# A change to a kernel

A Trainium2 kernel in raw Bass. Each change is traced through the code before it is run; then its result is given, and at the end why.

## The inputs

From the reference program:

~~~python
D_MODEL = 1024
BATCH = 1
SEQ = 512
DEPTH = 2
CHUNK = 64
N_MIXERS = 4
GROUP_W = D_MODEL // N_MIXERS
RET_HEADS = 4
RET_DIM = GROUP_W // RET_HEADS
SWA_Q_HEADS = 4
SWA_KV_HEADS = 2
SWA_DIM = GROUP_W // SWA_Q_HEADS
SWA_WINDOW = 128
SWA_PREV_CHUNKS = SWA_WINDOW // CHUNK - 1
MLA_HEADS = 4
MLA_NOPE = GROUP_W // MLA_HEADS
MLA_ROPE = MLA_NOPE // 2
MLA_V = GROUP_W // MLA_HEADS
MLA_Q_RANK = 3 * GROUP_W // 4
MLA_KV_RANK = GROUP_W // 2
QBLOCK = 128
S5_GROUP_CH = 16
S5_GROUPS = GROUP_W // S5_GROUP_CH
S5_STATE = 64
XA_HEADS = 4
XA_DIM = D_MODEL // XA_HEADS
MEM_TOKENS = 256
PEER_HEADS = 8
PEER_NKEYS = 128
PEER_EXPERTS = PEER_NKEYS * PEER_NKEYS
PEER_TOPK = 16
PEER_HALF = 128
PEER_BLOCK = 128
ROPE_THETA = 10000.0
EPS = 1e-6
NEG = -1e30
RET_COLS = 4 * RET_HEADS * RET_DIM
SWA_COLS = SWA_Q_HEADS * SWA_DIM + 2 * SWA_KV_HEADS * SWA_DIM
MLA_COLS = MLA_Q_RANK + MLA_KV_RANK + MLA_ROPE
S5_COLS = GROUP_W
N_IN = RET_COLS + SWA_COLS + MLA_COLS + S5_COLS
~~~

The reference program's inputs, by name, type and shape:

~~~text
x: float32 [1, 512, 1024]
mem: float32 [1, 256, 1024]
positions: int32 [1, 512]
g_mix: float32 [2, 1024]
w_in: float32 [2, 1024, 2144]
swa_sinks: float32 [2, 4]
swa_gq: float32 [2, 64]
swa_gk: float32 [2, 64]
mla_g_cq: float32 [2, 192]
mla_g_ckv: float32 [2, 128]
mla_w_uq: float32 [2, 192, 384]
mla_w_ukv: float32 [2, 128, 512]
mla_gq: float32 [2, 96]
mla_gk: float32 [2, 96]
s5_a_re: float32 [2, 16, 64]
s5_a_im: float32 [2, 16, 64]
s5_log_dt: float32 [2, 16]
s5_b_re: float32 [2, 16, 64, 16]
s5_b_im: float32 [2, 16, 64, 16]
s5_c_re: float32 [2, 16, 16, 64]
s5_c_im: float32 [2, 16, 16, 64]
s5_d: float32 [2, 256]
s5_w_glu: float32 [2, 256, 512]
g_out: float32 [2, 1024]
w_out: float32 [2, 1024, 1024]
g_xa: float32 [2, 1024]
g_mem: float32 [2, 1024]
xa_wq: float32 [2, 1024, 1024]
xa_wk: float32 [2, 1024, 1024]
xa_wv: float32 [2, 1024, 1024]
xa_wo: float32 [2, 1024, 1024]
xa_gq: float32 [2, 256]
xa_gk: float32 [2, 256]
g_ffn: float32 [2, 1024]
peer_wq: float32 [2, 1024, 2048]
peer_keys: float32 [2, 8, 2, 128, 128]
peer_u: float32 [2, 16384, 1024]
peer_v: float32 [2, 16384, 1024]
~~~

## The kernel

This version passes the check below. Parts that the changes do not touch are left out, as marked.

~~~python
import math
import numpy as np
import concourse.bass as bass
from concourse import mybir
from contextlib import ExitStack
F32 = mybir.dt.float32
I32 = mybir.dt.int32
U32 = mybir.dt.uint32
F32R = mybir.dt.float32r
ALU = mybir.AluOpType
ACT = mybir.ActivationFunctionType
AX = mybir.AxisListType
P = 128
DM = 1024
SEQ = 512
DEPTH = 2
CHUNK = 64
GW = 256
KT = DM // P
TT = SEQ // P
HD = 64
NH = 4
MEM = 256
MT = MEM // P
Q_RANK, KV_RANK, ROPE = 192, 128, 32
MD = HD + ROPE
XD = 256
PH, TOPK, NKEY = 8, 16, 128
EPS = 1e-6
NEG = -1e30
TWO_PI = 2 * math.pi
ALIGN = 256
# ... lines 33 to 35 left out
Z_TOK = 1888
GATE_GROUP = 4
Z_BLOCKS = [(0, 512), (512, 512), (1024, 512), (1536, 352)]
class Prepared:
    SIZE = TT * (Q_RANK + KV_RANK) + TT * 8 * HD + 2 * TT * 8 * (HD // 2)
    def __init__(self, store):
        self.xn = store[:, 0:TT * DM].rearrange("p (t d) -> p t d", t=TT)
        self.g = store[:, TT * DM:(TT + 1) * DM]
        at = 0
        def take(*shape):
            nonlocal at
            n = math.prod(shape)
            v = store[:, at:at + n]
            at += n
            return v
        self.lat = take(TT, Q_RANK + KV_RANK).rearrange("p (t d) -> p t d", t=TT)
        self.rot = take(TT, 8, HD).rearrange("p (t h d) -> p t h d", t=TT, h=8)
        self.t1, self.t2 = (take(TT, 8, HD // 2).rearrange("p (t h d) -> p t h d", t=TT, h=8) for n in range(2))
class Tally:
    def __init__(self):
        self.n = 0
    def one(self):
        self.n += 1
        return 1
# ... lines 60 to 64 left out
class Shared:
    def __init__(self, nc, i):
        self.nc, self.i = nc, i
        self.layer = None
    def at(self, name, ahead=0):
        v = self.i[name][bass.ds(self.layer + ahead, 1)]
        axes = " ".join("abcde"[:len(v.shape) - 1])
        rest = axes[2:]
        return v.rearrange(f"o {axes} -> (o a) {rest}") if rest else v.rearrange("o a -> (o a)")
# ... lines 74 to 115 left out
def norm_scalar(e, tiles, junk, ss, ms, squares_ready, to_root, rooted, loads=()):
# ... lines 117 to 127 left out
def norm_vector(e, done, tl, tiles, gains, xn, ss, ms, rs, squares_ready, to_root, rooted, rows_ready, loads=()):
    for t in range(len(tiles) + 1):
        if t < len(tiles):
            e.wait_ge(squares_ready, t + 1)
            e.tensor_scalar(ms[:, t:t + 1], ss[:, t:t + 1], 1.0 / DM, EPS, ALU.mult, ALU.add).then_inc(to_root, 1)
        if t:
# ... lines 134 to 137 left out
            e.wait_ge(rooted, t)
            e.reciprocal(rs[:, at], ms[:, at]).then_inc(done, tl.one())
# ... lines 140 to 163 stand in the diff
        e.wait_ge(freed[owners[n - 8]], owners[:n - 7].count(owners[n - 8]))
def transpose_job(e, dst, srcs, ident, pe_jobs):
    for k, s in enumerate(srcs):
# ... lines 167 to 180 left out
def tile_quarter(a, t, half):
# ... lines 182 to 190 stand in the diff
        self.loaded = sems[3:3 + self.RAW]
    def load(self, e):
        self.load_some(e, 0, KT * len(self.blocks))
    def load_some(self, e, lo, hi):
        for i in range(lo, hi):
            rows, col, width, _, _ = self.blocks[i // KT]
            if i >= self.RAW:
                e.wait_ge(self.split, i - self.RAW + 1)
            e.dma_start(self.raw[:, i % self.RAW, 0:width], rows[:, i % KT, col:col + width]).then_inc(self.loaded[i % self.RAW], 16)
    def round_first(self, e, pe_jobs):
        self.round_block(e, 0, pe_jobs, 0, self.SPLIT)
    def round_block(self, e, b, pe_jobs, lo=0, hi=KT):
# ... lines 203 to 218 left out
    def multiply(self, e, b, high, low, columns, owners, freed, pe_jobs, ready=None):
# ... lines 220 to 242 left out
class Unit:
    def __init__(self, scores, nk, scale, mask, sink, values, width, out, turned):
        self.scores, self.nk, self.scale, self.mask, self.sink = scores, nk, scale, mask, sink
        self.values, self.width, self.out, self.turned = values, width, out, turned
RING = 3
# ... lines 248 to 282 left out
def attend_vector(e, k, units, base, owners, done, tl, pe_jobs, vector_freed, s_ring, m, negm, sums, rsum, esink,
                  s_ready, p_ready, sink_ready):
    for s in range(len(units) + O_LAG):
        if s < len(units):
# ... lines 287 to 291 left out
            src, dst = k.bank[n % 8][:, 0:w], s_ring[:, s % RING, 0:w]
# ... lines 293 to 318 left out
def attend_scalar(e, k, units, base, pe_jobs, scalar_freed, s_ring, p_ring, pt_ring, negm, sums, esink,
                  s_ready, p_ready, sink_ready):
    for s in range(len(units) + T_LAG):
        if s < len(units):
# ... lines 323 to 329 left out
            e.activation(p_ring[:, s % RING, 0:w], s_ring[:, s % RING, 0:w], ACT.Exp, bias=negm[:, s:s + 1],
                         accum_out=sums[:, s:s + 1]).then_inc(p_ready, 1)
        old = s - T_LAG
        if old >= 0:
# ... lines 334 to 337 left out
            w = u.nk * P
# ... lines 339 to 345 stand in the diff
    freed = {"V": vector_freed, "A": scalar_freed}
    blocks = Z_BLOCKS + [(Z_TOK, GW)]
# ... lines 348 to 354 stand in the diff
                                                            ("are", "aim", "dt", "adt", "th", "red", "cred", "den", "nr", "t1", "t2"))
        nzr, nzi = (k.sb("s5_" + n, [P, 8], ctx=c, filled=False) for n in ("nzr", "nzi"))
        ti = k.sb("s5_ti", [P, 8], I32, ctx=c, filled=False)
        pw = k.sb("s5_pw", [P, 4, 8], ctx=c, filled=False)
        q1, q2 = (y[:, 2 * n:2 * n + 2, :, :].rearrange("p t m d -> p (t m) d") for n in range(2))
        with nc.Block() as block:
            @block.sync
            def _(e):
# ... lines 363 to 367 left out
                stream.load_some(e, stream.RAW, KT * len(blocks))
# ... lines 369 to 375 stand in the diff
                e.wait_ge(par_loaded, 48)
# ... lines 377 to 391 left out
            @block.vector
# ... lines 393 to 400 stand in the diff
                e.tensor_tensor(adt[:, :], are[:, :], dt[:, :], ALU.mult).then_inc(adt_ready, 1)
# ... lines 402 to 496 left out
def s5_scan(k, z, uT, y, s5, pre):
# ... lines 498 to 500 left out
    with ExitStack() as c:
# ... lines 502 to 510 left out
        with nc.Block() as block:
# ... lines 512 to 539 left out
            def _(e):
# ... lines 541 to 574 left out
                cc, ss = bcast(k.cos[:, :, :], 2, 8), bcast(k.sin[:, :, :], 2, 8)
# ... lines 576 to 605 left out
            def _(e):
                for t in range(TT):
                    e.activation(sig[:, t, 0:Q_RANK], z[:, t, C_CQ:C_CKV], ACT.Square, accum_out=lst[:, t:t + 1]).then_inc(lat_squared, 1)
                    e.activation(yg[:, t // 2, t % 2 * KV_RANK:(t % 2 + 1) * KV_RANK], z[:, t, C_CKV:C_KR], ACT.Square,
                                 accum_out=lst[:, TT + t:TT + t + 1]).then_inc(lat_squared, 1)
# ... lines 611 to 613 left out
                for t in range(TT):
                    e.activation(pre.lat[:, t, 0:Q_RANK], z[:, t, C_CQ:C_CKV], ACT.Copy, scale=lrs[:, t:t + 1]).then_inc(lat_made, 1)
                    e.activation(pre.lat[:, t, Q_RANK:], z[:, t, C_CKV:C_KR], ACT.Copy, scale=lrs[:, TT + t:TT + t + 1]).then_inc(lat_made, 1)
# ... lines 617 to 619 left out
                for t in range(TT):
# ... lines 621 to 632 stand in the diff
    widths = [SEQ - P * j for j in range(TT)]
    starts = [sum(widths[:j]) for j in range(TT)]
    NW, HALF = 6, ROPE // 2
    with ExitStack() as c:
        def sb(name, shape, dt=F32):
# ... lines 638 to 644 stand in the diff
        turned = sb("turned", [P, 2 * NH, SEQ])
        rT = mT = turned
# ... lines 647 to 653 stand in the diff
        qr = sb("qr", [P, TT, NW, HD])
# ... lines 655 to 684 left out
        def turn_heads(e, done, tl, x, turns):
            x1, x2 = x[:, :, :, HD:HD + HALF], x[:, :, :, HD + HALF:MD]
            cc, ss = (bcast(f[:, :, :].rearrange("p t (d two) -> p t d two", two=2)[:, :, :, 0], 2, NH) for f in (k.cos, k.sin))
# ... lines 688 to 692 left out
        with nc.Block() as block:
            @block.sync
            def _(e):
# ... lines 696 to 701 left out
                e.dma_start(wukv[:, :], k.at("mla_w_ukv")).then_inc(w_loaded, 16)
# ... lines 703 to 708 stand in the diff
                e.memset(turned[HD:P, :, :], 0.0).then_inc(zeroed, 1)
# ... lines 710 to 713 left out
                e.wait_ge(win_squared, 1)
# ... lines 715 to 729 left out
            def _(e):
                tl = Tally()
                done = vec
                def settle():
                    e.wait_ge(done, tl.n)
# ... lines 735 to 741 left out
                for n, (r, col) in enumerate(((P, 0), (HD, 1), (P, 0))):
                    e.wait_ge(pe_jobs, n + 1)
                    gain = (gcq if n < 2 else gckv)[0:r, col:col + 1]
# ... lines 745 to 797 left out
                e.tensor_reduce(var[:, :], sq[:, :, :], AX.X, ALU.add).then_inc(done, tl.one())
                settle()
                e.tensor_scalar(var[:, :], var[:, :], 1.0 / HD, EPS, ALU.mult, ALU.add).then_inc(to_root, 1)
                e.wait_ge(rooted, 3)
                e.reciprocal(rs[:, :], var[:, :]).then_inc(done, tl.one())
                settle()
                e.tensor_tensor(sq[:, :, :], cen[:, :, :], bcast(rs[:, :], 2, HD), ALU.mult).then_inc(done, tl.one())
# ... lines 805 to 812 stand in the diff
                        some = slice(column(kind, t, heads[0]), column(kind, t, heads[-1]) + 1)
# ... lines 814 to 844 left out
            def _(e):
# ... lines 846 to 856 left out
                for n in range(J_UP, J_RS):
                    e.wait_ge(pe_jobs, n + 1)
                    t = (n - J_UP) // 2
                    if (n - J_UP) % 2 == 0:
                        src = k.bank[n % 8][:, 0:NH * MD].rearrange("p (h d) -> p h d", h=NH)
                        e.activation(mq[:, t, :, :], src, ACT.Copy)
                        e.activation(kf[:, t, :, :], src, ACT.Square).then_inc(scalar_freed, 1)
                    else:
                        e.activation(kv[:, t, :], k.bank[n % 8][:, :], ACT.Copy)
                        src = k.bank[n % 8][:, :].rearrange("p (h two d) -> p h two d", two=2, h=NH)[:, :, 0, :]
# ... lines 867 to 906 left out
            def _(e):
# ... lines 908 to 945 left out
                for n in range(J_FULL, base):
# ... lines 947 to 950 left out
                    src = mq if h < NH else kf
# ... lines 952 to 995 left out
def mix_cross(k, y, memory, ffn_gain, ffn_stream):
    nc = k.nc
# ... lines 998 to 1003 stand in the diff
    freed = {"V": vector_freed, "A": scalar_freed}
    G = TT * 4
    def v_freed(n):
        return owners[:n + 1].count("V")
    def a_freed(n):
        return owners[:n + 1].count("A")
    with ExitStack() as c:
# ... lines 1011 to 1023 stand in the diff
        kT = flat[:, MT * DM:].rearrange("p (h a n) -> p h a n", h=NH, a=2)
        qT = xn[:, 0:TT, :].rearrange("p t (a n) -> p (t a) n", a=2)
        yn = xn[:, 0:TT, :].rearrange("p t (m d) -> p (t m) d", m=4)
# ... lines 1027 to 1037 left out
        turn = len(owners)
# ... lines 1039 to 1055 stand in the diff
                    e.dma_start(dst[:, :], k.at(name)).then_inc(gains_loaded, 16)
                stream.load_some(e, stream.RAW, KT * len(stream.blocks))
                e.dma_start(ffn_gain[:, :], k.at("g_ffn")).then_inc(k.ffn_gain_loaded, 16)
                ffn_stream.load_some(e, 0, ffn_stream.RAW)
            @block.gpsimd
            def _(e):
                e.wait_ge(stream.split, KT * O0)
# ... lines 1063 to 1066 left out
            def _(e):
                def y_squares(lo, hi):
                    for n in range(lo, hi):
                        e.activation(y_junk[:, n, :], yv[:, n, :], ACT.Square, accum_out=yss[:, n:n + 1]).then_inc(y_squared, 1)
                def copies(dst, first, some, half):
                    for t in some:
# ... lines 1073 to 1088 stand in the diff
                copies(k_tok, K_FIRST, range(MT), 0)
                stream.round_block(e, O0, pe_jobs, 0, stream.SPLIT)
                copies(k_tok, K_FIRST + MT, range(MT), 1)
# ... lines 1092 to 1095 left out
                e.activation(st[:, 16:24], st[:, 16:24], ACT.Sqrt).then_inc(head_rooted, 1)
# ... lines 1097 to 1118 left out
                e.activation(st[:, 0:16], st[:, 0:16], ACT.Sqrt).then_inc(head_rooted, 1)
# ... lines 1120 to 1123 left out
                for n in range(8):
                    high_part(e, turn + n, k, quarter(hh, n % 4, n // 4), pe_jobs, highs)
# ... lines 1126 to 1132 stand in the diff
                done = vec
# ... lines 1134 to 1140 left out
                def add_to_x(first, half):
                    for t in range(TT):
# ... lines 1143 to 1145 left out
                        e.tensor_tensor(xs, xs, k.bank[n % 8][:, :], ALU.add).then_inc(vector_freed, 1)
                def head_squares(tok, t, half, at):
                    e.wait_ge(done, tl.n)
                    some = tok[:, t, half * 512:(half + 1) * 512]
                    e.tensor_tensor(xn[:, TT, 0:512], some, some, ALU.mult).then_inc(done, tl.one())
                    e.wait_ge(done, tl.n)
                    e.tensor_reduce(st[:, at + NH * t + 2 * half:at + NH * t + 2 * half + 2],
                                    xn[:, TT, 0:512].rearrange("p (h d) -> p h d", h=2), AX.X, ALU.add).then_inc(done, tl.one())
# ... lines 1154 to 1160 stand in the diff
                                           op0=ALU.mult, op1=ALU.subtract).then_inc(mem_low, 1)
# ... lines 1162 to 1164 left out
                e.tensor_scalar(yms[:, :], yss[:, :], 1.0 / GW, EPS, ALU.mult, ALU.add).then_inc(y_to_root, 1)
                stream.low_block(e, K1, 3, 4)
                e.wait_ge(y_rooted, 1)
                e.reciprocal(yrs[:, :], yms[:, :]).then_inc(done, tl.one())
# ... lines 1169 to 1195 left out
                for half in range(2):
# ... lines 1197 to 1202 left out
                    for n in range(4):
                        e.wait_ge(pe_jobs, first + n + 1)
                        e.tensor_scalar(qT[:, 4 * half + n, :], k.bank[(first + n) % 8][:, :], gq[:, n % 2:n % 2 + 1], None, ALU.mult)\
                         .then_inc(vector_freed, 1)
                e.wait_ge(head_rooted, 2)
                e.reciprocal(qr[:, 0:NH * TT], st[:, 0:NH * TT]).then_inc(done, tl.one())
# ... lines 1209 to 1211 left out
                attend_vector(e, k, units, base, owners, done, tl, pe_jobs, vector_freed, s_ring, m, negm, sums, rsum,
                              esink, s_ready, p_ready, sink_ready)
# ... lines 1214 to 1219 stand in the diff
                    stream.multiply(e, b, high, low, False, owners, freed, pe_jobs, ready)
                def turned(first):
                    return {0: (vector_freed, v_freed(first + 3)), 4: (vector_freed, v_freed(first + 7))}
# ... lines 1223 to 1258 left out
                for n in range(8):
# ... lines 1260 to 1263 left out
                    e.wait_ge(vector_freed, v_freed(last))
# ... lines 1265 to 1269 left out
def ffn_blocks(k):
    wq = k.at("peer_wq").rearrange("(k p) n -> p k n", p=P)
# ... lines 1272 to 1278 stand in the diff
    owners = ["V"] * 8 + ["A"] * 32
    freed = {"V": vector_freed, "A": scalar_freed}
    HH = 2 * PH
# ... lines 1282 to 1289 stand in the diff
            @block.sync
            def _(e):
                stream.load_some(e, stream.RAW, KT * len(stream.blocks))
                e.dma_start(keys[:, :, :], k.at("peer_keys")).then_inc(k_loaded, 16)
# ... lines 1294 to 1297 left out
                    e.dma_start(scores[t], s_all[:, t, :, :]).then_inc(s_stored, 16)
# ... lines 1299 to 1305 stand in the diff
                for n in range(8, 40):
# ... lines 1307 to 1319 left out
                e.activation(k.pair[3][:, :], xn[:, 0, :], ACT.Copy).then_inc(h_kept, 1)
                e.wait_ge(h_kept, 1)
# ... lines 1322 to 1328 stand in the diff
            def _(e):
# ... lines 1330 to 1356 left out
def peer_experts(k, hh_, hl_, scores, gates, acts, ring):
    nc = k.nc
    HH = 2 * PH
    KK = PH * TOPK
    SET = 4
# ... lines 1362 to 1371 left out
    RING = 4
# ... lines 1373 to 1375 left out
    step, exped, vec, sel_ready, idx_ready, ramp_ready, held, turned, second_ready, oh_ready, g_done, staged, u_round, u_split, \
        a_done, gelu_done = k.sems[:16]
    s_loaded, u_loaded, stored, stored_first, a_stored = k.sems[16:18], k.sems[18:21], k.sems[21:23], k.sems[23:25], k.sems[25:29]
# ... lines 1379 to 1384 stand in the diff
        s_cur = sb("s", [P, HH, NKEY])
        best, best_i = sb("best", [P, HH, TOPK]), sb("best_i", [P, HH, TOPK], U32)
# ... lines 1387 to 1411 left out
        v_early = sb("v_early", [P, 4, DM], F32R)
        ah, al = (sb(n, [P, RING, DENSE], F32R) for n in ("ah", "al"))
        v_late = hh_[:, :, :, :].rearrange("p t k n -> p (t k n)").rearrange("p (x d) -> p x d", d=DM)
# ... lines 1415 to 1420 stand in the diff
        value_slot = [stages[:, 1, n * DM:(n + 1) * DM] for n in range(8)]
# ... lines 1422 to 1461 left out
        with nc.Block() as block:
# ... lines 1463 to 1539 left out
            def _(e):
# ... lines 1541 to 1606 left out
                with e.Fori(0, TURNS - 1) as turn:
                    for n in range(BODY):
                        chunk(turn, BODY + n)
# ... lines 1610 to 1617 stand in the diff
                    e.wait_ge(u_round, n - 1)
# ... lines 1619 to 1650 left out
            def _(e):
                tl = Tally()
                rows_done = Tally()
                def settle():
                    e.wait_ge(step, tl.n)
# ... lines 1656 to 1658 left out
                def dot(some=1):
                    for _ in range(some):
# ... lines 1661 to 1663 left out
                        e.tensor_tensor_reduce(out=slot, in0=slot, in1=h_own, scale=1.0, scalar=0.0, op0=ALU.mult, op1=ALU.add,
                                               accum_out=dots[:, j:j + 1]).then_inc(dotted, rows_done.one())
# ... lines 1666 to 1776 left out
                def spread(t):
                    e.wait_ge(turned, 3 * t)
                    keys = bcast(k.iota[:, :], 1, SET)
# ... lines 1780 to 1828 left out
                for n in range(AHEAD, NKEY):
# ... lines 1830 to 1832 left out
                    split_value(n)
# ... lines 1834 to 1843 stand in the diff
                    if lo == 0 and n >= 2:
# ... lines 1845 to 1861 left out
                for n in range(NKEY):
# ... lines 1863 to 1870 left out
                    for t in busy:
                        for part in range(KT // STEPS):
                            spread(t, (n - START[t]) * (KT // STEPS) + part)
                            experts(n, part * STEPS, (part + 1) * STEPS)
                def chunk(turn, n, begins, ends):
# ... lines 1876 to 1882 stand in the diff
                        if ends:
                            mm.then_inc(bank_done, 1)
                    if not ends:
# ... lines 1886 to 1895 left out
def trunk(nc, i, out, scratch, debug=None):
    outer = ExitStack()
    with outer:
        k = Shared(nc, i)
        def sb(name, shape, dt=F32, ctx=outer, filled=True, side="left"):
            if ctx is not outer:
                name = f"{name}{k.layer}"
            v = ctx.enter_context(nc.sbuf_tensor(name, shape, dt, side=side))
            rest = -(-math.prod(shape[1:]) // 8) * 32 % ALIGN
            if filled and rest:
                ctx.enter_context(nc.sbuf_tensor(name + "_pad", [P, (ALIGN - rest) // 4], F32, side=side))
            return v
# ... lines 1908 to 1927 stand in the diff
            pos = sb("pos", [P, TT], I32, c)
# ... lines 1929 to 1932 left out
            mem, memn, junk = (sb(n, [P, MT, DM], F32, c) for n in ("mem", "memn", "mem_junk"))
# ... lines 1934 to 1939 stand in the diff
                    e.dma_start(pos[:, :], i["positions"]).then_inc(loaded, 16)
                    e.dma_start(inv[:, :], i["c_inv"]).then_inc(loaded, 16)
                    e.dma_start(mem[:, :, :], i["mem"][0].rearrange("(t p) d -> p t d", p=P)).then_inc(mem_loaded, 16)
                    e.dma_start(k.ident[:, :], i["c_ident"]).then_inc(loaded, 16)
                    e.dma_start(k.iota[:, :], i["c_iota"]).then_inc(loaded, 16)
                    e.dma_start(k.x_sb[:, :, :], i["x"][0].rearrange("(t p) d -> p t d", p=P)).then_inc(x_loaded, 16)
                    e.dma_start(k.mix_gain, k.at("g_mix")).then_inc(k.mix_gain_loaded, 16)
# ... lines 1947 to 1951 left out
                def _(e):
# ... lines 1953 to 1957 left out
                    e.wait_ge(vec, tl.n)
# ... lines 1959 to 1961 left out
                    e.wait_ge(squares_ready, MT)
                    e.tensor_scalar(ms[:, :], ss[:, :], 1.0 / DM, EPS, ALU.mult, ALU.add).then_inc(to_root, 1)
                    e.wait_ge(rooted, 1)
                    e.reciprocal(rs[:, :], ms[:, :]).then_inc(vec, tl.one())
# ... lines 1966 to 1971 stand in the diff
                        t, half = n // 2, n % 2
                        e.wait_ge(rows_ready, t + 1)
# ... lines 1974 to 1976 left out
                def _(e):
                    e.wait_ge(mem_loaded, 16)
                    for t in range(MT):
                        e.activation(junk[:, t, :], mem[:, t, :], ACT.Square, accum_out=ss[:, t:t + 1]).then_inc(squares_ready, 1)
                    e.wait_ge(to_root, 1)
                    e.activation(ms[:, :], ms[:, :], ACT.Sqrt).then_inc(rooted, 1)
# ... lines 1983 to 1985 left out
                    for n in range(4):
# ... lines 1987 to 1993 stand in the diff
                return
            with nc.Block() as block:
                @block.sync
                def _(e):
                    e.dma_start(debug[n][bass.ds(k.layer, 1)].rearrange("o (t p) d -> p (o t) d", p=P), k.x_sb[:, :, :]).then_inc(k.sems[0], 16)
                    e.wait_ge(k.sems[0], 16)
            k.section_ends()
        for layer in range(DEPTH):
            k.layer = layer
            with ExitStack() as c:
# ... lines 2004 to 2006 left out
                pre = Prepared(sb("pre", [P, Prepared.SIZE], F32, z_context))
                with ExitStack() as c2:
                    s5 = Shared(nc, i)
                    uT = sb("uT", [P, 2, SEQ], F32, c2)
                    s5.E = sb("s5_E", [P, 2, 8, SEQ], F32, c2)
                    s5.b, s5.cc = (sb("s5_" + n, [P, 2, 8, P], F32, c2) for n in ("b", "cc"))
                    s5.cz = sb("s5_cz", [P, 3, 8, P], F32, c2)
# ... lines 2014 to 2020 stand in the diff
                ffn_stream = Stream(k, "p_w", ffn_context, k.ffn_stream, ffn_blocks(k), side="right")
                mix_cross(k, y, scratch["memory"], ffn_gain, ffn_stream)
            dump(0)
            with ExitStack() as c:
                hh_, hl_ = (sb(n, [P, TT, KT, P], F32R, c) for n in ("h_high", "h_low"))
# ... lines 2026 to 2031 stand in the diff
            def _(e):
                stored = k.sems[0]
                e.dma_start(out[0].rearrange("(t p) d -> p t d", p=P), k.x_sb[:, :, :]).then_inc(stored, 16)
# ... lines 2035 to 2099 left out
~~~

## The check

Each version is built for the chip and then run in the instruction-level simulator with its race detector on. The run must end, and the outputs must be finite and agree with the reference within bounds. A version can fail by a data race, a semaphore race, a deadlock, NaN or inf, wrong values, a read of memory that it has not written, or a refusal by the build. The simulator fills memory that was never written with NaN and refuses most reads of bytes that still belong to an earlier tile. The race detector takes semaphore waits and drains, with what follows from them, as order. Queue order serves between TensorE's matmuls and transposes, except in the row-tile case below; on another engine it does not order a compute instruction's write after an earlier compute instruction's read, whatever the distance. It also counts as data races, when nothing orders them, two engines on one PSUM bank and 32-partition quadrant, reads included; two matmuls from different row tiles of one tiling mode into one bank and quadrant; and two Pool instructions in which different Q7 cores both read or both write the same 16 partitions, the cores being counted from each operand's start partition. A wait on an engine's compute instruction covers its earlier compute instructions. Most reads of SBUF or PSUM bytes last written under another tensor's name are refused, padding included.

## Change 1, to the kernel above

~~~diff
--- before.py
+++ after.py
@@ -140,24 +140,28 @@
             e.wait_ge(done, tl.n)
             e.scalar_tensor_tensor(out=xn[:, t - 1, :], in0=tiles[t - 1], scalar=rs[:, at], in1=gains[t - 1],
                                    op0=ALU.mult, op1=ALU.mult).then_inc(rows_ready, 1)
-def squares_ahead(e, tiles, junk, ss, waits, squared):
-    for t, tile in enumerate(tiles):
+def squares_of_half(e, k, half, junk, waits, squared):
+    for t in range(TT):
         e.wait_ge(*waits[t])
-        if t:
-            e.wait_ge(squared, t)
-        e.activation(junk, tile, ACT.Square, accum_out=ss[:, t:t + 1]).then_inc(squared, 1)
-def root_all(e, ms, to_root, rooted):
+        if half or t:
+            e.wait_ge(squared, TT * half + t)
+        e.activation(junk, k.x_sb[:, t, half * 512:(half + 1) * 512], ACT.Square,
+                     accum_out=k.ss[:, TT * half + t:TT * half + t + 1]).then_inc(squared, 1)
+def root_of_squares(e, k, to_root, rooted):
     e.wait_ge(to_root, 1)
-    e.activation(ms[:, 0:TT], ms[:, 0:TT], ACT.Sqrt).then_inc(rooted, 1)
-def norm_rows(e, done, tl, tiles, gain, xn, ss, ms, rs, squared, to_root, rooted, gain_loaded, rows_ready):
-    e.wait_ge(squared, TT)
-    e.tensor_scalar(ms[:, 0:TT], ss[:, 0:TT], 1.0 / DM, EPS, ALU.mult, ALU.add).then_inc(to_root, 1)
+    e.activation(k.ms[:, 0:TT], k.ms[:, 0:TT], ACT.Sqrt).then_inc(rooted, 1)
+def inverse_root(e, k, done, tl, squared, to_root, rooted):
+    e.wait_ge(squared, 2 * TT)
+    e.tensor_tensor(k.ms[:, TT:2 * TT], k.ss[:, 0:TT], k.ss[:, TT:2 * TT], ALU.add).then_inc(done, tl.one())
+    e.wait_ge(done, tl.n)
+    e.tensor_scalar(k.ms[:, 0:TT], k.ms[:, TT:2 * TT], 1.0 / DM, EPS, ALU.mult, ALU.add).then_inc(to_root, 1)
     e.wait_ge(rooted, 1)
-    e.reciprocal(rs[:, 0:TT], ms[:, 0:TT]).then_inc(done, tl.one())
+    e.reciprocal(k.rs[:, 0:TT], k.ms[:, 0:TT]).then_inc(done, tl.one())
     e.wait_ge(done, tl.n)
+def norm_rows(e, k, gain, xn, gain_loaded, rows_ready):
     e.wait_ge(gain_loaded, 16)
     for t in range(TT):
-        e.scalar_tensor_tensor(out=xn[:, t, :], in0=tiles[t], scalar=rs[:, t:t + 1], in1=gain,
+        e.scalar_tensor_tensor(out=xn[:, t, :], in0=k.x_sb[:, t, :], scalar=k.rs[:, t:t + 1], in1=gain,
                                op0=ALU.mult, op1=ALU.mult).then_inc(rows_ready, 1)
 def bank_free(e, n, owners, freed):
     if n >= 8:
@@ -182,9 +186,9 @@
     return a[:, t, half * 4:half * 4 + 4, :]
 class Stream:
     RAW, SPLIT = 4, 4
-    def __init__(self, k, name, ctx, sems, blocks, side="left"):
+    def __init__(self, k, name, ctx, sems, blocks, side="left", raw=None):
         self.k, self.blocks = k, blocks
-        self.raw = k.sb(name + "_raw", [P, self.RAW, 512], ctx=ctx, side=side)
+        self.raw = k.sb(name + "_raw", [P, self.RAW, 512], ctx=ctx, side=side) if raw is None else raw
         self.high = k.sb(name + "_high", [P, self.SPLIT, 512], F32R, ctx=ctx, side=side)
         self.low = k.sb(name + "_low", [P, self.SPLIT, 512], F32R, ctx=ctx, side=side)
         self.rounded, self.split, self.used = sems[0:3]
@@ -339,7 +343,7 @@
             e.activation(pt_ring[:, old % RING, 0:w], k.bank[n % 8][:, 0:w], ACT.Copy).then_inc(scalar_freed, 1)
 def projection(k, z, y, uT, s5, pre):
     nc, i = k.nc, k.i
-    unused, to_root, rooted, rows_ready, pe_jobs, vector_freed, scalar_freed, unused_too, \
+    unused, unused_1, unused_2, rows_ready, pe_jobs, vector_freed, scalar_freed, unused_3, \
         par_loaded, vec, dt_ready, exp_ready, adt_ready, angle_ready, sine_ready, unit_ready, highs = k.sems[:17]
     cb_loaded = k.sems[25]
     owners = ["V"] * 8 + ["A"] * 18
@@ -348,7 +352,6 @@
     with ExitStack() as c:
         xn = pre.xn
         hh, hl = (k.sb(n, [P, KT, SEQ], F32R, ctx=c) for n in ("m_hh", "m_hl"))
-        ms, rs = (k.sb(n, [P, 8], ctx=c) for n in ("ms", "rs"))
         w_in = k.at("w_in").rearrange("(k p) n -> p k n", p=P)
         stream = Stream(k, "m_w", c, k.sems[18:25], [(w_in, col, n, 8 + 4 * b, 4 if b < 4 else 2) for b, (col, n) in enumerate(blocks)])
         are, aim, dt, adt, th, red, cred, den, nr, t1, t2 = (k.sb("s5_" + n, [P, 8], ctx=c, filled=False) for n in
@@ -369,7 +372,6 @@
                 e.wait_ge(cb_loaded, 32)
             @block.scalar
             def _(e):
-                root_all(e, ms, to_root, rooted)
                 stream.round_first(e, pe_jobs)
                 for n in range(8):
                     high_part(e, n, k, quarter(hh, n % 4, n // 4), pe_jobs, highs)
@@ -393,8 +395,7 @@
             def _(e):
                 tl = Tally()
                 done = vec
-                norm_rows(e, done, tl, [k.x_sb[:, t, :] for t in range(TT)], k.mix_gain, xn, k.ss, ms, rs,
-                          k.mix_squared, to_root, rooted, k.mix_gain_loaded, rows_ready)
+                norm_rows(e, k, k.mix_gain, xn, k.mix_gain_loaded, rows_ready)
                 for n in range(8):
                     low_part(e, n, k, quarter(hh, n % 4, n // 4), quarter(hl, n % 4, n // 4), highs, n + 1, vector_freed)
                 e.wait_ge(dt_ready, 1)
@@ -621,12 +622,12 @@
                     e.wait_ge(pe_jobs, 16 + t + 1)
                     e.activation(sig[:, t, :], k.bank[t][:, GW:2 * GW], ACT.Sigmoid).then_inc(sig_ready, 1)
         k.section_ends()
-def mixers(k, z, y, pre):
+def mixers(k, z, y, pre, memory):
     nc = k.nc
     p_loaded, w_loaded, m_loaded, pe_jobs, vec, vector_freed, scalar_freed, to_root, rooted, squares_made, \
         win_ready, q_ready, keys_ready, silu_ready, zeroed, masks_rounded, scored, limited, raised, flipped, copied, \
         weighed, divided, sink_ready, sink_raised, \
-        pool, win_turned, win_squared = k.sems[:28]
+        pool, win_turned, win_squared, retained = k.sems[:29]
     J_LAT, J_RT, J_UP, J_RS, J_WIN, J_RV, J_FULL, base = 0, 3, 11, 19, 35, 41, 45, 53
     owners = ["V"] * 3 + ["A"] * 16 + ["V"] * 16 + ["A"] * 18
     freed = {"V": vector_freed, "A": scalar_freed}
@@ -638,7 +639,7 @@
             return k.sb("a_" + name, shape, dt, ctx=c, filled=False)
         gw, gq, gk = sb("gw", [P, NW * HD]), sb("gq", [P, MD]), sb("gk", [P, MD])
         gcq, gckv, sinks = sb("gcq", [P, 2]), sb("gckv", [P, 1]), sb("sinks", [P, NH])
-        mask_w, mask_m, mask_r = sb("mask_w", [P, 2 * P]), sb("mask_m", [P, P]), sb("mask_r", [P, NH, SEQ])
+        mask_w, mask_m, mask_r = sb("mask_w", [P, 2 * P]), sb("mask_m", [P, P]), k.cross_front[:, :].rearrange("p (h n) -> p h n", h=NH)
         ident_r, mask_wr, mask_mr = sb("ident_r", [P, P], F32R), sb("mask_wr", [P, 2 * P], F32R), sb("mask_mr", [P, P], F32R)
         wuq, wukv = sb("wuq", [P, 2, NH * MD]), sb("wukv", [P, 512])
         lat, rot, t1, t2 = pre.lat, pre.rot, pre.t1, pre.t2
@@ -647,7 +648,8 @@
         shared = sb("shared", [P, NH * sum(widths)])
         sm = shared[:, :].rearrange("p (h w) -> p h w", h=NH)
         p_ring, pt_ring = (shared[:, n * RING * SEQ:(n + 1) * RING * SEQ].rearrange("p (r w) -> p r w", r=RING) for n in range(2))
-        o, cen, sq = (sb(n, [P, TT * NH, HD]) for n in ("o", "cen", "sq"))
+        o = sb("o", [P, TT * NH, HD])
+        cen, sq = (k.cross_mem[:, n * DM:(n + 1) * DM].rearrange("p (t d) -> p t d", d=HD) for n in range(2))
         sg = sb("sg", [P, TT, GW])
         mu, var, rs = (sb(n, [P, TT * NH]) for n in ("mu", "var", "rs"))
         qk = sb("qk", [P, TT, NW, HD])
@@ -703,6 +705,13 @@
                 e.dma_start(mask_r[:, :, :], k.i["c_ret"]).then_inc(m_loaded, 16)
                 e.dma_start(mask_w[:, :], k.i["c_window"]).then_inc(m_loaded, 16)
                 e.dma_start(mask_m[:, :], k.i["c_causal"][:, SEQ - P:SEQ]).then_inc(m_loaded, 16)
+                e.dma_start(k.cross_gain[:, :], k.at("g_mem")).then_inc(k.cross_mem_loaded, 16)
+                e.wait_ge(vector_freed, 3 + 16)
+                wk = k.at("xa_wk").rearrange("(k p) n -> p k n", p=P)
+                for q in range(Stream.RAW):
+                    e.dma_start(k.cross_front[:, q * 512:(q + 1) * 512], wk[:, q, 0:512]).then_inc(k.cross_loaded[q], 16)
+                e.wait_ge(retained, 1)
+                e.dma_start(k.cross_mem.rearrange("p (k n) -> p k n", k=KT), memory).then_inc(k.cross_mem_loaded, 16)
             @block.gpsimd
             def _(e):
                 tl = Tally()
@@ -805,8 +814,7 @@
                 settle()
                 e.wait_ge(silu_ready, 1)
                 e.tensor_tensor(y[:, :, 0, :], sq[:, :, :].rearrange("p (t h) d -> p t (h d)", t=TT), sg[:, :, :],
-                                ALU.mult).then_inc(done, tl.one())
-                settle()
+                                ALU.mult).then_inc(retained, 1)
                 for p in range(len(pieces) + O_LAG):
                     if p < len(pieces):
                         kind, t, lo, nk, heads = pieces[p]
@@ -998,6 +1006,7 @@
     g_loaded, gains_loaded, mem_loaded, mem_high, mem_low, y_squared, y_to_root, y_rooted, y_rows, \
         x_squared, x_to_root, x_rooted, x_rows, pe_jobs, vector_freed, scalar_freed, vec, highs, \
         s_ready, p_ready, sink_ready, head_root, head_rooted, heads_ready = k.sems[:24]
+    f_squared, f_to_root, f_rooted, f_warmed = k.sems[31:35]
     K_FIRST, Y_FIRST, MIX, K_HEADS, V_FIRST, X_FIRST, Q_FIRST, Q_HEADS, V_SECOND, Q_LATER, base = \
         0, 4, 12, 16, 24, 26, 34, 42, 46, 48, 52
     owners = ["A"] * 4 + ["V"] * 8 + ["V"] * 4 + ["V"] * 4 + ["V"] * 4 + ["A"] * 2 + ["V"] * 8 + ["A"] * 8 + ["V"] * 4 + ["A"] * 2 + ["V"] * 4
@@ -1011,13 +1020,13 @@
         def sb(name, shape, dt=F32):
             return k.sb("x_" + name, shape, dt, ctx=c)
         mh, ml = sb("mh", [P, KT, MEM], F32R), sb("ml", [P, KT, MEM], F32R)
-        go, g, gq, gk, gm = sb("go", [P, DM]), sb("g", [P, DM]), sb("gq", [P, 2]), sb("gk", [P, 2]), sb("gm", [P, KT])
+        go, g, gq, gk, gm = sb("go", [P, DM]), sb("g", [P, DM]), sb("gq", [P, 2]), sb("gk", [P, 2]), k.cross_gain
         xn = sb("xn", [P, TT + 1, DM])
         hh, hl = sb("hh", [P, KT, SEQ], F32R), sb("hl", [P, KT, SEQ], F32R)
         yss, yms, yrs = sb("yss", [P, G]), sb("yms", [P, G]), sb("yrs", [P, G])
         ss, ms, rs = sb("ss", [P, 8]), sb("ms", [P, 8]), sb("rs", [P, 8])
         q_tok = sb("q", [P, TT, DM])
-        k_tok = sb("k", [P, MT, DM])
+        k_tok = k.cross_mem.rearrange("p (t d) -> p t d", t=MT)
         mem = k_tok[:, :, :].rearrange("p t (a n) -> p (t a) n", n=MEM)
         flat = y[:, :, :, :].rearrange("p t m d -> p (t m d)")
         v_tok = flat[:, 0:MT * DM].rearrange("p (t d) -> p t d", t=MT)
@@ -1039,17 +1048,15 @@
         owners = owners + ["V"] * 16
         src = [k.x_sb[:, t, :] for t in range(TT)]
         K0, K1, O0, O1, V0, Q0, Q1, V1, W0, W1 = range(10)
-        stream = Stream(k, "x_w", c, k.sems[24:31],
+        stream = Stream(k, "x_w", c, k.sems[24:27] + k.cross_loaded,
                         [(k.at(name).rearrange("(k p) n -> p k n", p=P), half * 512, 512, first, jobs) for name, half, first, jobs in (
                             ("xa_wk", 0, K_FIRST, MT), ("xa_wk", 1, K_FIRST + MT, MT), ("w_out", 0, MIX, TT), ("w_out", 1, MIX + 8, TT),
                             ("xa_wv", 0, V_FIRST, MT), ("xa_wq", 0, Q_FIRST, TT), ("xa_wq", 1, Q_FIRST + TT, TT), ("xa_wv", 1, V_SECOND, MT),
-                            ("xa_wo", 0, turn + 8, TT), ("xa_wo", 1, turn + 12, TT))])
+                            ("xa_wo", 0, turn + 8, TT), ("xa_wo", 1, turn + 12, TT))],
+                        raw=k.cross_front[:, 0:Stream.RAW * 512].rearrange("p (r n) -> p r n", r=Stream.RAW))
         with nc.Block() as block:
             @block.sync
             def _(e):
-                e.dma_start(gm[:, :], k.at("g_mem")).then_inc(mem_loaded, 16)
-                e.dma_start(mem[:, :, :], memory).then_inc(mem_loaded, 16)
-                stream.load_some(e, 0, stream.RAW)
                 e.dma_start(go[:, :], k.at("g_out")).then_inc(g_loaded, 16)
                 e.dma_start(g[:, :], k.at("g_xa")).then_inc(g_loaded, 16)
                 for name, dst in (("xa_gq", gq), ("xa_gk", gk)):
@@ -1073,16 +1080,14 @@
                         n = first + t
                         e.wait_ge(pe_jobs, n + 1)
                         e.activation(dst[:, t, half * 512:(half + 1) * 512], k.bank[n % 8][:, :], ACT.Copy).then_inc(scalar_freed, 1)
-                y_squares(0, 6)
-                e.wait_ge(mem_loaded, 32)
+                e.wait_ge(k.cross_mem_loaded, 32)
                 for q in range(KT):
                     e.activation(mh[:, q, :], mem[:, q, :], ACT.Copy, scale=gm[:, q:q + 1]).then_inc(mem_high, 1)
                     stream.round_block(e, K0, pe_jobs, q, q + 1)
-                    y_squares(6 + q, 7 + q)
+                    y_squares(q, q + 1)
                 for q in range(4):
                     stream.round_block(e, K1, pe_jobs, q, q + 1)
-                    if q < 2:
-                        y_squares(14 + q, 15 + q)
+                    y_squares(8 + 2 * q, 10 + 2 * q)
                 e.wait_ge(y_to_root, 1)
                 e.activation(yms[:, :], yms[:, :], ACT.Sqrt).then_inc(y_rooted, 1)
                 stream.round_block(e, K1, pe_jobs, 4)
@@ -1126,7 +1131,11 @@
                 stream.round_block(e, W0, pe_jobs, stream.SPLIT)
                 stream.round_block(e, W1, pe_jobs)
                 ffn_stream.round_block(e, 0, pe_jobs, 0, ffn_stream.SPLIT)
-                squares_ahead(e, src, flat[:, 0:DM], k.ss, [(vector_freed, v_freed(turn + 12 + t)) for t in range(TT)], k.ffn_squared)
+                for half in range(2):
+                    squares_of_half(e, k, half, flat[:, 0:512], [(vector_freed, v_freed(turn + 8 + 4 * half + t)) for t in range(TT)], f_squared)
+                    if half == 0:
+                        e.activation(k.ms[:, 0:TT], k.ss[:, 0:TT], ACT.Sqrt).then_inc(f_warmed, 1)
+                root_of_squares(e, k, f_to_root, f_rooted)
             @block.vector
             def _(e):
                 tl = Tally()
@@ -1154,7 +1163,7 @@
                 def head_means(some):
                     e.wait_ge(done, tl.n)
                     e.tensor_scalar(st[:, some], st[:, some], 1.0 / XD, EPS, ALU.mult, ALU.add).then_inc(head_root, 1)
-                e.wait_ge(mem_loaded, 32)
+                e.wait_ge(k.cross_mem_loaded, 32)
                 for q in range(KT):
                     e.wait_ge(mem_high, q + 1)
                     e.scalar_tensor_tensor(out=ml[:, q, :], in0=mem[:, q, :], scalar=gm[:, q:q + 1], in1=mh[:, q, :].bitcast(F32),
@@ -1214,6 +1223,8 @@
                 lows(turn, 16)
                 add_to_x(turn + 8, 0)
                 add_to_x(turn + 12, 1)
+                e.wait_ge(f_warmed, 1)
+                inverse_root(e, k, done, tl, f_squared, f_to_root, f_rooted)
             @block.tensor
             def _(e):
                 def dense(b, high, low, ready=None):
@@ -1272,7 +1283,7 @@
     return [(wq, b * 512, 512, 8 + 4 * b, 4) for b in range(4)]
 def peer_scores(k, hh_, hl_, scores, ring, g, stream):
     nc = k.nc
-    unused, k_loaded, unused_too, to_root, rooted, rows_ready, pe_jobs, vector_freed, scalar_freed, vec, \
+    unused, k_loaded, unused_1, unused_2, unused_3, rows_ready, pe_jobs, vector_freed, scalar_freed, vec, \
         highs, s_stored = k.sems[:12]
     u_rounded, u_low, u_loaded, h_kept = k.sems[19], k.sems[20], k.sems[21:23], k.sems[23]
     u, uh, ul = ring
@@ -1282,8 +1293,7 @@
     with ExitStack() as c:
         s_all = k.sb("p_s", [P, TT, 2 * PH, NKEY], ctx=c)
         xn = k.sb("p_xn", [P, TT, DM], ctx=c)
-        ms, rs = (k.sb(n, [P, 8], ctx=c) for n in ("p_ms", "p_rs"))
-        keys = k.sb("p_keys", [P, HH, NKEY], ctx=c)
+        keys = k.cross_front[:, 0:HH * NKEY].rearrange("p (h n) -> p h n", h=HH)
         qT = k.sb("p_qT", [P, HH, SEQ], ctx=c)
         src = [k.x_sb[:, t, :] for t in range(TT)]
         with nc.Block() as block:
@@ -1299,7 +1309,6 @@
                 e.wait_ge(s_stored, 16 * TT)
             @block.scalar
             def _(e):
-                root_all(e, ms, to_root, rooted)
                 for n in range(8):
                     high_part(e, n, k, tile_quarter(hh_, n % 4, n // 4), pe_jobs, highs)
                 stream.round_block(e, 0, pe_jobs, stream.SPLIT)
@@ -1322,7 +1331,7 @@
             @block.vector
             def _(e):
                 tl = Tally()
-                norm_rows(e, vec, tl, src, g[:, :], xn, k.ss, ms, rs, k.ffn_squared, to_root, rooted, k.ffn_gain_loaded, rows_ready)
+                norm_rows(e, k, g[:, :], xn, k.ffn_gain_loaded, rows_ready)
                 for n in range(8):
                     low_part(e, n, k, tile_quarter(hh_, n % 4, n // 4), tile_quarter(hl_, n % 4, n // 4), highs, n + 1, vector_freed)
             @block.gpsimd
@@ -1379,6 +1388,7 @@
     dotted, raised, weighed, added, chunk_done, bank_done, v_round, v_split, gated, act_round, act_split, base_loaded = k.sems[29:41]
     v_loaded, act_loaded, g_loaded = k.sems[41:45], k.sems[45:49], k.sems[49:51]
     row_got, value_got = k.sems[53:59], k.sems[59:67]
+    x_squared, x_to_root, x_rooted, x_warmed = k.sems[67:71]
     with ExitStack() as c:
         def sb(name, shape, dt=F32):
             return k.sb("t_" + name, shape, dt, ctx=c)
@@ -1415,6 +1425,7 @@
         vh, vl = ([store[:, 2 * part + n, :] for store in (v_early, v_late) for n in range(2)] for part in range(2))
         vt = k.at("peer_v").rearrange("(a c) d -> a c d", c=NKEY)
         tiles = [(t, half) for t in range(1, TT) for half in range(2)]
+        last_tiles = [(t, half) for half in range(2) for t in range(1, TT)]
         ut = k.at("peer_u")
         u_rows, v_rows = (k.i[n].rearrange("l e d -> (l e) d") for n in ("peer_rows", "peer_v"))
         row_slot = [rows[:, n, :] for n in range(6)]
@@ -1610,8 +1621,12 @@
                 if k.layer + 1 < DEPTH:
                     for slot in range(A_SLOTS):
                         e.wait_ge(a_stored[slot], 16 * (NKEY // A_SLOTS))
-                    squares_ahead(e, [k.x_sb[:, t, :] for t in range(TT)], act[:, :, :].rearrange("p a n -> p (a n)")[:, 0:DM], k.ss,
-                                  [(gated, NKEY + 1 + 2 * t) for t in range(TT)], k.mix_squared)
+                    junk = act[:, :, :].rearrange("p a n -> p (a n)")[:, 0:512]
+                    for half in range(2):
+                        squares_of_half(e, k, half, junk, [(gated, NKEY + 1 + (TT - 1) * half + t) for t in range(TT)], x_squared)
+                        if half == 0:
+                            e.activation(k.ms[:, 0:TT], k.ss[:, 0:TT], ACT.Sqrt).then_inc(x_warmed, 1)
+                    root_of_squares(e, k, x_to_root, x_rooted)
             @block.gpsimd
             def _(e):
                 def split_u(n):
@@ -1834,10 +1849,13 @@
                     add_value(n)
                 e.wait_ge(added, KK)
                 e.tensor_tensor(k.x_sb[:, 0, :], k.x_sb[:, 0, :], own_sum, ALU.add).then_inc(gated, 1)
-                for n, (t, half) in enumerate(tiles):
+                for n, (t, half) in enumerate(last_tiles):
                     e.wait_ge(bank_done, n + 1)
                     xs = k.x_sb[:, t, half * 512:(half + 1) * 512]
                     e.tensor_tensor(xs, xs, k.bank[2 * t + half][:, :], ALU.add).then_inc(gated, 1)
+                if k.layer + 1 < DEPTH:
+                    e.wait_ge(x_warmed, 1)
+                    inverse_root(e, k, step, tl, x_squared, x_to_root, x_rooted)
             @block.tensor
             def _(e):
                 def experts(n, lo, hi):
@@ -1876,7 +1894,7 @@
                     s = n % RING
                     e.wait_ge(act_split, turn * BODY + n + 1)
                     e.wait_ge(v_split, turn * BODY + n + 1)
-                    for t, half in tiles:
+                    for t, half in last_tiles if ends else tiles:
                         for m, (l, r) in enumerate(((ah, vh), (ah, vl), (al, vh))):
                             mm = e.matmul(k.bank[2 * t + half][:, :], l[:, s, (t - 1) * P:t * P], r[s][:, half * 512:(half + 1) * 512],
                                           start=(begins and m == 0), stop=(ends and m == 2))
@@ -1908,20 +1926,23 @@
         k.sb = sb
         k.pair = [outer.enter_context(nc.psum_tensor(f"pair{n}", [P, 1024], F32)) for n in range(4)]
         k.bank = [k.pair[n // 2][:, n % 2 * 512:(n % 2 + 1) * 512] for n in range(8)]
-        k.mix_gain_loaded, k.mix_squared = (outer.enter_context(nc.semaphore(n)) for n in ("mix_gain_loaded", "mix_squared"))
+        k.mix_gain_loaded = outer.enter_context(nc.semaphore("mix_gain_loaded"))
         k.sems = [outer.enter_context(nc.semaphore(f"s{n}")) for n in range(72)]
-        k.ffn_gain_loaded, k.ffn_squared = (outer.enter_context(nc.semaphore(n)) for n in ("ffn_gain_loaded", "ffn_squared"))
+        k.ffn_gain_loaded = outer.enter_context(nc.semaphore("ffn_gain_loaded"))
         k.ffn_stream = [outer.enter_context(nc.semaphore(f"ffn_stream{n}")) for n in range(7)]
+        k.cross_loaded = [outer.enter_context(nc.semaphore(f"cross_loaded{n}")) for n in range(Stream.RAW)]
+        k.cross_mem_loaded = outer.enter_context(nc.semaphore("cross_mem_loaded"))
         k.all_sems = range(k.sems[0].num, k.sems[-1].num + 1)
         k.sems_and_mix = range(k.mix_gain_loaded.num, k.sems[-1].num + 1)
-        k.sems_and_ffn = range(k.sems[0].num, k.ffn_stream[-1].num + 1)
+        k.sems_and_ffn = range(k.sems[0].num, k.cross_mem_loaded.num + 1)
         k.x_sb = sb("x_sb", [P, TT, DM])
         k.ident = sb("ident", [P, P])
         k.iota = sb("iota", [P, P])
         k.cos = sb("cos", [P, TT, HD // 2])
         k.sin = sb("sin", [P, TT, HD // 2])
         front = sb("front", [P, TT * DM])
-        k.ss = sb("ss", [P, 8])
+        norms = sb("norms", [P, 3, 2 * TT])
+        k.ss, k.ms, k.rs = (norms[:, n, :] for n in range(3))
         k.mix_gain = front[:, GATE_GROUP * (SEQ - P):GATE_GROUP * (SEQ - P) + DM]
         k.layer = 0
         with ExitStack() as c:
@@ -1934,6 +1955,7 @@
             memT = sb("memT", [P, KT, MEM], F32, c)
             ss, ms, rs = (sb("mem_" + n, [P, MT], F32, c) for n in ("ss", "ms", "rs"))
             loaded, vec, angles, sines, x_loaded, mem_loaded, squares_ready, to_root, rooted, rows_ready, pe_jobs, copied, stored = k.sems[0:13]
+            x_squared, x_to_root, x_rooted = k.sems[13:16]
             with nc.Block() as block:
                 @block.sync
                 def _(e):
@@ -1966,6 +1988,7 @@
                     e.wait_ge(vec, tl.n)
                     for t in range(MT):
                         e.tensor_scalar(memn[:, t, :], mem[:, t, :], rs[:, t:t + 1], None, ALU.mult).then_inc(rows_ready, 1)
+                    inverse_root(e, k, vec, tl, x_squared, x_to_root, x_rooted)
                 @block.tensor
                 def _(e):
                     for n in range(4):
@@ -1987,7 +2010,9 @@
                         e.wait_ge(pe_jobs, n + 1)
                         e.activation(quarter(memT, n // 2, n % 2), k.bank[n][:, :].rearrange("p (k t) -> p k t", k=4), ACT.Copy)\
                          .then_inc(copied, 1)
-                    squares_ahead(e, [k.x_sb[:, t, :] for t in range(TT)], front[:, 0:DM], k.ss, [(x_loaded, 16)] * TT, k.mix_squared)
+                    for half in range(2):
+                        squares_of_half(e, k, half, front[:, 0:512], [(x_loaded, 16)] * TT, x_squared)
+                    root_of_squares(e, k, x_to_root, x_rooted)
             k.section_ends()
         def dump(n):
             if debug is None:
@@ -2014,7 +2039,11 @@
                     s5.mag, s5.cs, s5.sn, s5.zr, s5.zi = (sb("s5_" + n, [P, 8], F32, c2) for n in ("mag", "cs", "sn", "zr", "zi"))
                     projection(k, z, y, uT, s5, pre)
                     s5_scan(k, z, uT, y, s5, pre)
-                mixers(k, z, y, pre)
+                cross_context = ExitStack()
+                k.cross_gain = sb("x_gm", [P, KT], F32, cross_context, side="right")
+                k.cross_front = sb("x_front", [P, NH * SEQ], F32, cross_context, side="right")
+                k.cross_mem = sb("x_mem", [P, MT * DM], F32, cross_context, side="right")
+                mixers(k, z, y, pre, scratch["memory"])
                 z_context.close()
                 ffn_context = ExitStack()
                 ffn_gain = sb("p_g", [P, DM], F32, ffn_context, side="right")
@@ -2026,6 +2055,7 @@
                 ring = [front[:, 0:3 * KT * P].rearrange("p (r k n) -> p r k n", r=3, k=KT)] + [sb(n, [P, 2, KT, P], F32R, c) for n in ("t_uh", "t_ul")]
                 peer_scores(k, hh_, hl_, scratch["scores"], ring, ffn_gain, ffn_stream)
                 ffn_context.close()
+                cross_context.close()
                 peer_experts(k, hh_, hl_, scratch["scores"], scratch["gates"], scratch["acts"], ring)
         with nc.Block() as block:
             @block.sync
~~~

### Trace

1. Hunks in order.
- Norm helpers: squares now by half row into `k.ss[:, 0:8]`; new `root_of_squares`, `inverse_root`; `norm_rows` only scales.
- `Stream`: optional `raw`.
- `projection`: semaphores renamed, root and `ms`/`rs` dropped.
- `mixers`: `retained` = sems[28]; `mask_r`, `cen`, `sq` move to `k.cross_front`, `k.cross_mem`; prefetch DMAs added.
- `mix_cross`: loads removed, `k_tok`, `gm` and raw moved, y squares redistributed, norm squares by half with a Sqrt between halves.
- `peer_scores`: keys in `cross_front`, root removed.
- `peer_experts`: sems[67:71], last bank order by half, the same squares and Sqrt.
- `trunk`: new semaphores, `norms`, three right-side tensors, norm in the first block.

2. Unpack counts. `projection` lists 17 names for 17. `mixers` lists 28 old names plus `retained`, for 29. `peer_scores` lists 12 for 12. `mix_cross` takes [31:35] while its stream takes [24:27] plus four `cross_loaded`, seven in all, which matches `sems[0:3]` and `sems[3:3 + self.RAW]`. `peer_experts` ends `value_got` at 66 and starts at 67; 72 exist. These agree.

3. Does the `mask_r` overlay get overwritten too early? The wk loads follow `e.wait_ge(vector_freed, 3 + 16)`. Owners are V for jobs 0..2, A for 3..18, V for 19..34, so count 19 is the end of J_RS, the retention scores. q = 0..3 writes columns 0:512 up to 1536:2048 of a 2048-wide tensor. Other readers of `mask_r` lie in unprinted lines; the printed ones close it.

4. Does the memory load overwrite `cen` or `sq`? The last printed read is the multiply of `sq` into `y[:, :, 0, :]`, now `.then_inc(retained, 1)`, and the sync queue waits `retained` 1 first. A wait on that instruction covers Vector's earlier ones. The removed settle guarded only y group 0; `tl` is not advanced for it, so later counts stay consistent. In `mix_cross` the consumers wait `cross_mem_loaded` 32, being two DMAs of 16. Both increments are needed for 32, so no partial mix can satisfy it.

5. Are the prefetch counts kept across the section end? The new semaphores lie after `k.sems[-1]`, thus outside `all_sems`, and inside `sems_and_ffn`, whose end moved to `cross_mem_loaded.num`. Which range each section clears is left out. The allocation order makes the range contiguous.

6. `mix_cross` stream: `load_some(e, stream.RAW, ...)` remains, so items 4 on are loaded after `split` waits, and 0..3 come from `mixers` with the same `xa_wk` columns 0:512. y squares: q = 0..7 gives 0..7; then q = 0 gives 8,9 and q = 3 gives 14,15. Sixteen as before.

7. Half-row squares in `mix_cross`, by hand. Half 0, t = 0: waits vector_freed for turn+8, writes junk and `ss[:, 0:1]`, squared = 1. t = 1 waits squared 1; t = 3 waits squared 3 and turn+11, writes junk and `k.ss[:, 3:4]`, squared becomes 4 on completion. Half 1, t = 0 waits squared 4 and turn+12; t = 3 waits 7. Half 0's columns of x are disjoint from what `add_to_x(turn + 12, 1)` writes, so no conflict there.

8. Between the halves stands `e.activation(k.ms[:, 0:TT], k.ss[:, 0:TT], ACT.Sqrt).then_inc(f_warmed, 1)`. What orders its read of `ss[:, 3:4]` after the t = 3 accumulator write? The last ScalarE wait on `squared` before it is the one for value 3, executed ahead of the t = 3 activation; it covers t = 0..2 only. The wait for 4 is in half 1, after the Sqrt. `v_freed(turn + 11)` concerns Vector. No drain is printed. Only queue order stands between the write of `ss[:, 3:4]` and its read.

9. Does queue order serve on ScalarE? The checker accepts waits and drains, and queue order only between TensorE instructions. The Trainium skill, on VectorE's DRAIN, measured a ScalarE accumulator output used as the next operation's `scale` being read stale without a semaphore. The kernel itself waits before even overwriting junk (`if half or t: e.wait_ge(squared, ...)`). The pair is therefore unordered: a read-after-write data race.

10. Does the unused Sqrt result matter? `ms[:, 0:TT]` is overwritten by Vector after `e.wait_ge(f_warmed, 1)`, so values come out right; the write itself is ordered. The race is on the read of `ss`, independent of later use.

11. `inverse_root` there: waits squared 8, adds into `ms[:, 4:8]`, waits `done`, writes `ms[:, 0:4]`, then root, then reciprocal. Every link has a wait. Final `wait_ge(done, tl.n)` closes `rs`.

12. `peer_experts`: gated is NKEY+1 after row tile 0; last_tiles gives t = 1..3 half 0 at NKEY+2..4, half 1 at NKEY+5..7. Waits for half 0 are NKEY+1..4, for half 1 NKEY+4..7, correct. TensorE's last chunk issues in the same `last_tiles` order that `bank_done` n+1 assumes. The `x_warmed` Sqrt repeats step 8's gap: squared was waited at 3, `ss[:, 3:4]` read at once.

13. `peer_scores` keys: 16*128 = 2048 columns fit `cross_front`. `ffn_context` closes before `cross_context`, a proper stack on the right side. In the first block there is no Sqrt between halves, and `front` holds only junk; `inverse_root` waits 8. The space total cannot be formed: `mixers` roughly trades 16 KiB for 16 KiB, while `peer_scores` gains 8 KiB net in unseen room.

14. Weighing: counts, overlays and prefetch order close on printed lines. The Sqrt inserted after half 0 reads an accumulator column that nothing but ScalarE queue order precedes, on every schedule, first in layer 0's `mix_cross`. The forecast is a report of a data race on `norms`.

Verdict before the run: it fails with a data race (chance of passing: 12 in 100).

### Result

The version failed with a data race.

~~~text
RaceCondition: Single-core race (core 0)
READ(norms) without proper synchronization with prior op WRITE(norms) which is Activation instruction #410, but this READ is only synchronized with Activation instructions through #409.
Prior Instruction I-3580 : ACT Activation wait:S[s31]>=3 out=[dt.float32@front_set:[[4096, 128], [1, 512]], dt.float32@norms_set+3:[[24, 128], [1, 1]]] in=[dt.float32@x_sb_set+3072:[[4096, 128], [1, 512]], 0, 1, 0] func=ActivationFunctionType.Square  update:S[s31]++1
Current Instruction I-3581 : ACT Activation out=[dt.float32@norms_set+8:[[24, 128], [1, 4]]] in=[dt.float32@norms_set:[[24, 128], [1, 4]], 0, 1, 0] func=ActivationFunctionType.Sqrt  update:S[s34]++1
~~~

## Trying a fix

Step 8 found it: I-3580 writes `norms_set+3` as Activation #410, and I-3581, the Sqrt raising S[s34] (`f_warmed`), is ordered only through #409. A wait for `f_squared` at `TT` is missing; step 12's `x_warmed` Sqrt needs the same on `x_squared`.

~~~diff
--- before.py
+++ after.py
@@ -1135,4 +1135,5 @@
                     squares_of_half(e, k, half, flat[:, 0:512], [(vector_freed, v_freed(turn + 8 + 4 * half + t)) for t in range(TT)], f_squared)
                     if half == 0:
+                        e.wait_ge(f_squared, TT)
                         e.activation(k.ms[:, 0:TT], k.ss[:, 0:TT], ACT.Sqrt).then_inc(f_warmed, 1)
                 root_of_squares(e, k, f_to_root, f_rooted)
@@ -1626,4 +1627,5 @@
                         squares_of_half(e, k, half, junk, [(gated, NKEY + 1 + (TT - 1) * half + t) for t in range(TT)], x_squared)
                         if half == 0:
+                            e.wait_ge(x_squared, TT)
                             e.activation(k.ms[:, 0:TT], k.ss[:, 0:TT], ACT.Sqrt).then_inc(x_warmed, 1)
                     root_of_squares(e, k, x_to_root, x_rooted)
~~~

Each wait counts the four squares of half 0, already issued, so it cannot deadlock, and half 1's increments are ordered after it, so the count is not raced. The Sqrt then reads four finished columns. No count or space changes. The remaining risk is a later fault that the first report hid, in the prefetch overlays or the clearing ranges that rest on left-out lines; the printed waits make a pass likely. Chance of passing: 84 in 100.

The patched version passed the check.

The run confirms that the two waits clear the check; it was not run on a chip. The patch cures the fault: each Sqrt now follows the fourth square's completion. It keeps the whole change. The `x_squared` hunk closes the same gap by the code, but no run tested it alone.

## Why change 1 failed

The deciding rule is the stated check: waits and drains count as order, and queue order serves only between TensorE instructions. In the printed lines before the change, Vector read these columns, in `norm_rows` after `e.wait_ge(squared, TT)`; `root_all` on ScalarE read only `ms`, after `to_root`.

The stale-read measurement on the Trainium skill's VectorE page concerns a ScalarE accumulator output used as the next operation's `scale`; here the column is read as a tensor input. Even a stale value would not reach the output: Vector waits `f_warmed`, then overwrites `ms[:, 0:TT]` from `ms[:, TT:2 * TT]`.

The trace in hindsight. Step 8 decided it, and step 10 rightly found the Sqrt's result discarded.

Three steps hold a false sentence. Step 3 says the printed readers of `mask_r` close the overlay, but no line that reads `mask_r` is printed, only its definition and its load; step 14 repeats this when it says the overlays close on printed lines. Step 13 says "`front` holds only junk"; the first block also loads `k.mix_gain`, which is `front[:, 1536:2560]`. The junk in 0:512 misses it.

Step 12's second fault, the `x_warmed` Sqrt, is real by the same reading, but the report does not name it.

Step 3 (other `mask_r` readers), step 4 (last users of `cen` and `sq`), step 5 (which range each section clears) and step 13 (space) rested on left-out lines, in whole or in part. The patched version, which leaves all that alone, settles them for the check.

To carry over. On an engine other than TensorE, an instruction that reads what an earlier instruction of the same engine wrote needs a wait or a drain that covers that write, even if its result is thrown away. A loop whose waits trail by one leaves its last write uncovered.
